# A change to a kernel

A Trainium2 kernel in raw Bass. Each change is traced through the code before it is run; then its result is given, and at the end why.

## The inputs

From the reference program:

~~~python
D_MODEL = 1024
BATCH = 1
SEQ = 256
DEPTH = 2
REL_BUCKETS = 32
REL_MAX_EXACT = 16
REL_MAX_DIST = 128
ATTN_HEADS = 8
GLA_HEADS = 4
GLA_DK = 64
GLA_DV = 128
GLA_RANK = 16
GLA_TAU = 16.0
GLA_CHUNK = 64
SWA_HEADS = ATTN_HEADS
SWA_KV_HEADS = 2
SWA_DH = 64
SWA_WINDOW = 128
MOBA_HEADS = ATTN_HEADS
MOBA_KV_HEADS = 2
MOBA_DH = 128
MOBA_BLOCK = 256
MOBA_TOPK = 3
MOBA_Q_CHUNK = 32
EPS = 1e-6
A_WIDTH = GLA_HEADS * GLA_DV
B_WIDTH = SWA_HEADS * SWA_DH
C_WIDTH = MOBA_HEADS * MOBA_DH
EVEN_WIDTH = A_WIDTH + B_WIDTH
EVEN_SPLITS = (GLA_HEADS * GLA_DK, GLA_HEADS * GLA_DK, A_WIDTH, GLA_RANK, A_WIDTH,
               B_WIDTH, SWA_KV_HEADS * SWA_DH, SWA_KV_HEADS * SWA_DH, B_WIDTH)
EVEN_COLS = 2832
ODD_SPLITS = (C_WIDTH, MOBA_KV_HEADS * MOBA_DH, MOBA_KV_HEADS * MOBA_DH, C_WIDTH)
ODD_COLS = 2560
N_EVEN = (DEPTH + 1) // 2
N_ODD = DEPTH // 2
PLE_DIM = 256
N_EVEN_2 = (DEPTH + 1) // 2
N_ODD_2 = DEPTH // 2
DA_HEADS = 4
DA_HEAD_DIM = 64
ROPE_THETA = 500000.0
def setup_inputs(seed=0):
    out = dict(first_inputs(seed))
    for name, value in second_inputs(seed + 1).items():
        if name != "x":
            out[name + "_2"] = value
    for name, value in third_inputs(seed + 2).items():
        if name != "x":
            out[name + "_3"] = value
    return out
def setup_inputs(seed=0):
    import zlib
    import numpy as np
    out = dict(_drawn_inputs(seed))
    spreads = {}
    factors = {'c_ln_b_2': 2.748,
     'attn_norm_g_3': 2.7,
     'mla_q_norm_g_3': 8.0,
     'mla_kv_norm_g_3': 8.0,
     'ffn_norm_g_3': 4.087,
     'final_norm_g_3': 2.979}
    for name, (base, spread) in spreads.items():
        noise = np.random.default_rng([zlib.crc32(name.encode()), seed]).standard_normal(out[name].shape)
        drawn = base * np.exp(spread * noise) if base else spread * noise
        out[name] = jnp.asarray(drawn.astype(out[name].dtype))
    for name, factor in factors.items():
        out[name] = (out[name] * factor).astype(out[name].dtype)
    return out
~~~

## The kernel

This version passes the check below. Parts that the changes do not touch are left out, as marked.

~~~python
import concourse.bass as bass
from concourse import mybir
F32 = mybir.dt.float32
F32R = mybir.dt.float32r
I32 = mybir.dt.int32
U32 = mybir.dt.uint32
ALU = mybir.AluOpType
ACT = mybir.ActivationFunctionType
AX_X = mybir.AxisListType.X
ENG = mybir.EngineType
ds = bass.ds
P = 128
D = 1024
KT = D // P
SEQ = 256
NT = SEQ // P
META = 16
KEYS3 = META + SEQ
CHUNK = 2048
CW = CHUNK // KT
# ... lines 21 to 32 left out
TWO = (P, P)
# ... lines 34 to 45 left out
    at, table = 0, {}
# ... lines 47 to 50 left out
CONSTS, N_CONST = layout(
    ("ident", P), ("tri", P), ("same", P), ("half", 2), ("tril", P), ("causal", P + SEQ),
# ... lines 53 to 64 left out
        self.chunk = self.again = 0
# ... lines 66 to 68 left out
        other.chunk, other.again = self.chunk, AHEAD + MOE_CHUNKS
        return other
    def tell(self, ins, sem):
        ins.then_inc(sem, 1)
        self.sent[sem.num] = self.sent.get(sem.num, 0) + 1
    def told(self, sem):
        return sem, self.sent[sem.num]
    def next(self, sem, by=1):
        self.passed[sem.num] = self.passed.get(sem.num, 0) + by
        return sem, self.passed[sem.num]
    def step(self, ins):
        self.tell(ins, self.own)
# ... lines 81 to 84 left out
class Flow:
    def __init__(self, nc, name):
# ... lines 87 to 89 left out
        self.high_made, self.split, self.used = sem("high_made"), sem("split"), sem("used")
# ... lines 91 to 97 left out
SIGNALS = (
# ... lines 99 to 101 left out
    "gla_scored half_made heads_a heads_turned heads_v idx_added idx_made index_roped kd_made "
    "ke_made kept ki_copied ki_turned kr_copied kr_turned kv_added left line_stored logged masked masked_l "
    "meta_parts meta_turned mixed meta_cleared mla_roped normed ones_set pair_used out_stored outed p_loaded params parts_high parts_low "
# ... lines 105 to 111 stand in the diff
        def buf(name, shape, dtype=F32):
            return nc.alloc_sbuf_tensor(name, shape, dtype)
        self.ring = buf("ring", [P, RING, CHUNK])
        self.high = buf("high", [P, RING, CHUNK], F32R)
# ... lines 116 to 118 left out
        self.rows = buf("rows", [P, N_ROWS])
        self.wide = buf("wide", [P, 2, D])
        self.h = buf("h", [P, NT, D])
        self.xT = (buf("xT_high", [P, KT, KEYS3], F32R), buf("xT_low", [P, KT, KEYS3], F32R))
# ... lines 123 to 125 left out
        self.mix = buf("mix", [P, NT, D])
# ... lines 127 to 134 left out
        self.ps = nc.alloc_psum_tensor("ps", [P, 8, 512], F32)
# ... lines 136 to 141 left out
        self.main = Flow(nc, "chunk")
# ... lines 143 to 145 left out
    def const(self, name, rows=P):
        at, width = CONSTS[name]
        return self.consts[0:rows, at:at + width]
# ... lines 149 to 151 left out
        at, width = COLS[name]
        return self.cols[:, at:at + width]
    def row(self, name):
        at, width = ROWS[name]
        return self.rows[:, at:at + width]
    def area(self, at, *shape):
        n = 1
        for x in shape:
            n *= x
        v = self.work[:, at:at + n]
        names = "abcd"[:len(shape)]
        return v if len(shape) == 1 else v.rearrange(f"p ({' '.join(names)}) -> p {' '.join(names)}",
                                                     **dict(zip(names, shape)))
# ... lines 165 to 168 left out
    def mix_tile(self, t, rows):
        return self.mix[0:rows, t, :]
def stream_part(k, flow, first, last, offset):
    sp, stream = k.nc.sync, k.a["stream"]
    def load(n, turn):
        for half in range(2):
            if type(turn) is not int or n >= RING:
                sp.wait_ge(flow.split, turn * (2 * RING) + (2 * (n - RING) + half + 1))
# ... lines 177 to 191 left out
def split_high(A, k, flow, c, i=0, halves=(0, 1)):
# ... lines 193 to 199 left out
def split_low(V, k, flow, c, i=0, halves=(0, 1)):
    slot = c % RING
    for half in halves:
        cols = slice(half * HALF, (half + 1) * HALF)
        V.e.wait_ge(flow.high_made, i * (2 * RING) + (2 * c + half + 1))
        V.e.tensor_tensor(k.low[:, slot, cols], k.ring[:, slot, cols], k.high[:, slot, cols].bitcast(F32),
                          ALU.subtract).then_inc(flow.split, 1)
def wait_split(T, flow, c, i=0):
    T.e.wait_ge(flow.split, i * (2 * RING) + (2 * c + 2))
def weights(k, c, lo, n):
    slot = c % RING
    return k.high[:, slot, lo:lo + n], k.low[:, slot, lo:lo + n]
def times(T, out, x, w, start, stop, **more):
    T.e.matmul(out, x[0], w[0], start=start, stop=False, **more)
    T.e.matmul(out, x[0], w[1], start=False, stop=False, **more)
    return T.e.matmul(out, x[1], w[0], start=False, stop=stop, **more)
def high_times(T, out, x, w, start, **more):
    T.e.matmul(out, x[0], w[0], start=start, stop=False, **more)
    T.e.matmul(out, x[0], w[1], start=False, stop=False, **more)
def low_times(T, out, x, w, stop, **more):
    return T.e.matmul(out, x[1], w[0], start=False, stop=stop, **more)
def wait_high(T, k, short=0):
    T.e.wait_ge(k.s["parts_high"], T.passed[k.s["parts_low"].num] - short)
def wait_low(T, k, short=0):
    T.e.wait_ge(k.s["parts_low"], T.passed[k.s["parts_low"].num] - short)
def split_high_next(A, k, c, halves=(0, 1)):
    if c < k.n_chunks + A.again:
        split_high(A, k, k.main, c, 0, halves)
def split_low_next(V, k, c, halves=(0, 1)):
# ... lines 229 to 231 left out
    step = 2 if sum(tiles) <= 256 else 1
    return [range(k0, min(k0 + step, k_tiles)) for k0 in range(0, k_tiles, step)]
def turn_pe(T, k, src, tiles, k_tiles, freed="parts_low", at=0):
    width = sum(tiles)
    banks = turn_banks(tiles, k_tiles)
    for b, ks in enumerate(banks):
        if b >= 4:
            T.e.wait_ge(*T.next(k.s[freed]))
        for n, kt in enumerate(ks):
            col = n * width
            for t, rows in enumerate(tiles):
                ins = T.e.transpose(k.ps[0:P, at + b % 4, col:col + rows], src(t, rows)[:, kt * P:(kt + 1) * P],
                                    k.const("ident", rows)[:, 0:rows])
                col += rows
        T.tell(ins, k.s["turned"])
    T.next(k.s[freed], min(4, len(banks)))
def gain_of(k, gain, kt):
    if gain in ("first", "third"):
        at = 8 * ("first", "third").index(gain) + kt
        return k.both_gains[:, at:at + 1]
    return 1.0 if gain is None else k.col(gain, kt)
def turn_act(A, k, tiles, k_tiles, high, gain=None, at=0, k0=0):
    width = sum(tiles)
    for b, ks in enumerate(turn_banks(tiles, k_tiles)):
        A.e.wait_ge(*A.next(k.s["turned"]))
        for n, kt in enumerate(ks):
            g = gain_of(k, gain, k0 + kt)
            ins = A.e.activation(high[:, kt, 0:width], k.ps[:, at + b % 4, n * width:(n + 1) * width], ACT.Copy,
                                 scale=g)
        A.tell(ins, k.s["parts_high"])
def turn_dve(V, k, tiles, k_tiles, dst, gain=None, at=0, k0=0):
    width = sum(tiles)
    high, low = dst
    for b, ks in enumerate(turn_banks(tiles, k_tiles)):
        V.e.wait_ge(*V.next(k.s["parts_high"]))
        for n, kt in enumerate(ks):
            g = gain_of(k, gain, k0 + kt)
            ins = V.e.scalar_tensor_tensor(low[:, kt, 0:width], k.ps[:, at + b % 4, n * width:(n + 1) * width], g,
                                           high[:, kt, 0:width].bitcast(F32), ALU.mult, ALU.subtract)
        V.tell(ins, k.s["parts_low"])
def parts_made(T, k):
    T.e.wait_ge(k.s["parts_low"], T.passed[k.s["parts_low"].num])
def preload(A, k, func):
    A.e.activation(k.small[0:1, 218:219], k.small[0:1, 216:217], func)
def newton(V, k, out, var, scratch, done=None):
# ... lines 277 to 300 left out
        kt = 2 * b + n
        ins = T.e.transpose(k.ps[:, 4 + b, (n * NT + t) * P:(n * NT + t + 1) * P], k.h[:, t, kt * P:(kt + 1) * P],
                            k.const("ident"))
    return ins
def turn_pair(T, k, b, turned="turned"):
    turn_columns(T, k, b, 0)
    T.tell(turn_columns(T, k, b, 1), k.s[turned])
def turn_first(T, k, turned="turned"):
    turn_pair(T, k, 0, turned)
    turn_pair(T, k, 1, turned)
def turn_last(T, k, t, turned="turned"):
    for b in (2, 3):
        ins = turn_columns(T, k, b, t)
# ... lines 314 to 316 left out
    turn_dve(V, k, TWO, 4, k.xT, gain, at=4)
def turn_last_dve(V, k, gain):
    turn_dve(V, k, TWO, 4, tuple(part[:, 4:8, :] for part in k.xT), gain, at=6, k0=4)
def first_products(T, k, sem, bank):
    c = T.chunk
    high, low = k.xT
# ... lines 323 to 327 left out
        for kt in kts:
            high_times(*terms(t, kt), t == 0 and kt == 0, skip_group_check=True)
    def low_products(t, kts):
        for kt in kts:
# ... lines 332 to 340 left out
    T.e.wait_ge(k.main.split, 2 * c + 1)
# ... lines 342 to 367 left out
    high, low = k.xT
# ... lines 369 to 388 left out
        ins = meta_products_pe(T, k, c, range(KT))
# ... lines 390 to 394 left out
        ins = A.e.activation(k.work[:, SCR + t * 512:SCR + (t + 1) * 512], k.h[:, t, cols], ACT.Square,
                             accum_out=squares_of(k, 0)[:, 2 * half + t:2 * half + t + 1])
# ... lines 397 to 409 left out
def deferred_act(A, k, gain, sem, first, last, twice=False, start=False):
    turn_act(A, k, TWO, 4, k.xT[0], gain, at=4)
# ... lines 412 to 441 left out
def scale_twice_dve(V, k, ahead=None):
# ... lines 443 to 445 left out
        ins = V.e.tensor_tensor(gained[:, t, :], k.h[:, t, :], k.wide[:, 0, :], ALU.mult)
# ... lines 447 to 465 left out
    at = WIDE_ROWS.index(name)
# ... lines 467 to 486 left out
def meta_products_pe(T, k, c, kts):
    for kt in kts:
        w = weights(k, c, kt * CW, CW)
        T.e.matmul(k.ps[0:3 * META, 2, 0:CW], k.metaT[:, kt, :], w[0], start=(kt == 0), stop=False,
                   skip_group_check=True)
        ins = T.e.matmul(k.ps[0:META, 2, 0:CW], k.metaT[:, kt, 0:META], w[1], start=False, stop=(kt == KT - 1),
                         skip_group_check=True)
    return ins
def meta_sum_dve(V, k, n, mat, width=CW):
    prm = Third(k).prm[:, mat:mat + width]
    V.e.wait_ge(*V.next(k.s["meta_wide"]))
    V.tell(V.e.tensor_tensor(prm, prm, k.ps[0:META, 2, 0:width], ALU.add), k.s["meta_sum"])
def meta_pe(T, k):
    T.e.wait_ge(*T.next(k.s["normed"]))
    for kt in range(KT):
        ins = T.e.transpose(k.ps[:, 7, kt * META:(kt + 1) * META], meta_of(k)[:, kt * P:(kt + 1) * P],
                            k.const("ident", META)[:, 0:META])
# ... lines 504 to 506 left out
    high, low = k.metaT[:, :, 0:META], k.metaT[:, :, 2 * META:3 * META]
# ... lines 508 to 517 left out
class Round:
# ... lines 519 to 525 left out
        self.bank, self.turned = k.ps[:, 4 + par, :], k.ps[:, 6 + par, 0:2 * P]
# ... lines 527 to 529 left out
    def count(self):
# ... lines 531 to 544 left out
def dense_pe(T, k, u):
    high, low = k.xT
# ... lines 547 to 549 left out
    def products(f, c, m, kts):
        for kt in kts:
            ins = times(T, k.ps[:, 4 + f, m * SEQ:(m + 1) * SEQ], weights(k, c, kt * CW + m * P, P),
                        (high[:, kt, 0:SEQ], low[:, kt, 0:SEQ]), m == 0 and kt == 0, kt == KT - 1,
                        skip_group_check=True)
        return ins
    def high_products(m, kts):
        for kt in kts:
# ... lines 558 to 561 left out
        for kt in kts:
# ... lines 563 to 565 left out
    def first():
        T.e.wait_ge(flow.split, 2 * c0 + 1)
# ... lines 568 to 615 left out
        ins = T.e.matmul(k.ps[:, 6, t * P:(t + 1) * P], k.const("tril")[:, P - 1:P].to_broadcast([P, P]),
                         scale_rows(k)[1][:, t, :], start=True, stop=True)
# ... lines 618 to 636 left out
        T.tell(sums(1, t, 0, c, stop=True), k.s["ffn_made"])
    sums(0, 0, 1, c)
    T.tell(sums(1, 0, 1, c, stop=True), k.s["ffn_made"])
# ... lines 640 to 647 left out
def skip_split(A, k, flow, c, i=0):
    if type(i) is not int or c < k.n_chunks + A.again:
        split_high(A, k, flow, c, i)
def skip_split_low(V, k, flow, c, i=0):
# ... lines 652 to 655 left out
    places, sums, (high, low) = hidden_of(k)
# ... lines 657 to 685 left out
    places, sums, (high, low) = hidden_of(k)
# ... lines 687 to 699 left out
        ins = V.e.tensor_scalar(diagonal[:, t, :], k.const("ident"), scale_of(k)[:, t:t + 1], None, ALU.mult)
# ... lines 701 to 737 left out
    rows = dst.shape[0]
# ... lines 739 to 753 left out
        self.jobs, self.banks = jobs, banks
# ... lines 755 to 770 left out
def heads_made_first(T, k, jobs, n):
    T.e.wait_ge(k.s["heads_v"], jobs.base["heads_v"] + (n + 1) // 2)
    if n > 1:
        T.e.wait_ge(k.s["heads_a"], jobs.base["heads_a"] + n // 2)
# ... lines 775 to 783 left out
def jobs_dve(V, k, jobs, banks, part):
    for n in part:
        turned = V.next(k.s["heads_turned"])
        if n % 2 == 0:
            V.e.wait_ge(*turned)
            V.tell(V.e.tensor_copy(*job_copy(k, banks, n, jobs[n])), k.s["heads_v"])
# ... lines 790 to 799 left out
        self.at, self.all = (0, keys[0]), sum(keys)
# ... lines 801 to 821 left out
        bank, at = self.outs[h % 2]
        return k.ps[:, bank, at:at + NT * self.dv]
def step_pe(T, k, a, s):
    ident = k.const("ident")
# ... lines 826 to 853 left out
        bank, at = a.prob[h % 2]
# ... lines 855 to 876 left out
        ins = A.e.activation(L, L, ACT.Exp, bias=nmax[:, s, t:t + 1], accum_out=total[:, s, t:t + 1])
    A.tell(ins, k.s["soft"])
def spread_act(A, k, a, s):
    h = s - 1
    if not 0 <= h < a.heads:
        return
    bank, at = a.prob[h % 2]
    A.e.wait_ge(*A.next(k.s["probs_turned"]))
    if h >= 2:
        A.e.wait_ge(*A.next(k.s["weighed"]))
    ins = A.e.copy(k.probT[:, h % 2, 0:3, :].rearrange("p b w -> p (b w)"), k.ps[:, bank, at:at + 3 * P])
    if a.meta:
        ins = A.e.copy(k.probM[0:META, h % 2, :, :].rearrange("p b w -> p (b w)"), a.meta_rows(k))
    A.tell(ins, k.s["spread"])
    if h == a.heads - 1:
        A.next(k.s["weighed"], 2)
def mask_dve(V, k, a, s):
    nmax, total, extra = stats(k)
    if s >= a.heads:
        return
    V.e.wait_ge(*V.next(k.s["scored"]))
    if s >= 2:
        V.e.wait_ge(*V.next(k.s["probs_turned"]))
    V.tell(V.e.scalar_tensor_tensor(a.logits(k, s), a.scores(k, s), a.scale, a.bias(s), ALU.mult, ALU.add),
           k.s["masked_l"])
    V.e.wait_ge(*V.told(k.s["masked_l"]))
    if a.sink is not None:
        V.e.wait_ge(*V.next(k.s["sunk"]))
    for t in range(NT):
        ins = V.e.tensor_reduce(nmax[:, s, t:t + 1], a.row_of(k, s, t), AX_X, ALU.max, negate=True)
    V.tell(ins, k.s["topped"])
    if s == a.heads - 1:
        V.next(k.s["probs_turned"], 2)
# ... lines 910 to 920 left out
        ins = V.e.tensor_tensor(a.out(h), got, total[:, h, :].unsqueeze(2).to_broadcast([P, NT, a.dv]), ALU.mult)
# ... lines 922 to 977 left out
        ins = T.e.matmul(k.ps[0:8, 6 + kind, 0:BIAS], k.small[0:33, 192:200], bucket[:, kind, 0:BIAS],
                         start=True, stop=True)
    T.tell(ins, k.s["bias_made"])
def bias_vectors_act(A, k):
    A.e.wait_ge(*A.next(k.s["bias_made"]))
    line = k.mix[0:8, 0, 0:2 * BIAS].rearrange("p (b w) -> p b w", b=2)
# ... lines 984 to 992 left out
def bias_of(k):
    return k.area(6144, 8, BIAS)
# ... lines 995 to 1000 left out
def chunk_pe(T, k, m, tiles, after=None, within=None, bank=None):
    c = T.chunk
    high, low = k.xT
    wait_split(T, k.main, c)
    if m >= 2:
        evac = T.next(k.s["evac"])
        if bank is None:
            T.e.wait_ge(*evac)
    for t, rows in enumerate(tiles):
        if t == NT:
            T.e.wait_ge(*T.next(k.s["meta_sum"]))
            ins = meta_products_pe(T, k, c, range(KT))
        else:
            out = k.ps[0:rows, m % 2 if bank is None else bank, t * CW:(t + 1) * CW]
        for kt in range(KT if t < NT else 0):
# ... lines 1016 to 1018 left out
            ins = times(T, out, x, weights(k, c, kt * CW, CW), kt == 0, kt == KT - 1)
# ... lines 1020 to 1024 left out
def evac_act(A, k, dst, m, func=None, at=None, r=None, bank=None):
    A.e.wait_ge(k.main.used, A.chunk + 1)
    got = k.ps[:, m % 2 if bank is None else bank, :].rearrange("p (t w) -> p t w", t=NT)
    at = m * CW if at is None else at
    if r is None:
        ins = A.e.activation(dst[:, :, at:at + CW], got, func or ACT.Copy)
    else:
        for t in range(NT):
# ... lines 1033 to 1041 stand in the diff
            T.e.wait_ge(*T.next(k.s["added"]))
# ... lines 1043 to 1049 stand in the diff
            high_times(*terms(kt), kt == 0)
        wait_low(T, k, 1 - part)
        for kt in pair:
            ins = low_times(*terms(kt), kt == 3)
# ... lines 1054 to 1060 stand in the diff
    if n == 7 and part == 1:
        T.next(k.s["added"], 3)
def half_dve(V, k, n):
# ... lines 1064 to 1070 left out
def last_halves_pe(T, k, router=False, fresh=True):
    added = k.s["added"]
    for n in (4, 5, 6):
        for part in range(2):
            half_pe(T, k, n, part, fresh and n == 4)
# ... lines 1076 to 1081 left out
    for part in range(2):
        half_pe(T, k, 7, part)
# ... lines 1084 to 1113 left out
class Even:
    def __init__(self, k):
# ... lines 1116 to 1118 left out
        self.qeT, self.keT = k.area(0, 2, SEQ), k.area(512, 2, SEQ)
        self.kd, self.g, self.qe, self.ke = (k.area(at, NT, 256) for at in (1024, 1536, 2048, 2560))
        self.state = k.area(3072, 3, 2 * P)
        self.up, self.downT = k.work[0:16, 4608:4864], k.work[0:16, 4864:5120]
        self.attT = k.area(5120, 4, NT, P)
# ... lines 1124 to 1127 left out
        self.down_parts = tuple(part[:, 0:128].rearrange("p (k c) -> p k c", k=KT) for part in k.smallT)
        self.z, self.b, self.b_last = (k.ps[:, n, :].rearrange("p (t w) -> p t w", t=NT) for n in (3, 4, 5))
        self.jobs = head_pairs(lambda t: self.qe[:, t, :], 0, self.qeT) + \
# ... lines 1131 to 1139 left out
    def swa(self, k):
# ... lines 1141 to 1145 left out
        return Steps(
# ... lines 1147 to 1149 left out
            lambda n: bias[:, head(n), :], lambda n: k.mix[:, :, 512 + head(n) * 64:512 + (head(n) + 1) * 64], 64,
            (6, 7), ((3, 0), (4, 0)), ((3, 384), (4, 384)), sink=lambda n: sinks[:, head(n):head(n) + 1], paired=True)
EVEN_BANKS, SWA_BANKS = (2, 3), (5, 2)
# ... lines 1153 to 1158 left out
    c, (high, low) = T.chunk, k.xT
    wait_split(T, k.main, c)
    evac = T.next(k.s["evac"])
# ... lines 1162 to 1167 left out
        for kt in range(4 * half, 4 * half + 4):
# ... lines 1169 to 1177 left out
    at, got = EVEN_GATES[m], k.ps[:, even_bank(m), :].rearrange("p (t w) -> p t w", t=NT)
    for t in range(NT):
        ins = A.e.activation(g.pr[:, t, at:at + CW], got[:, t, :], ACT.Tanh, scale=half_scale(k)[:, t:t + 1])
# ... lines 1181 to 1183 left out
def gate_dve(V, k, g, m):
    at, got = EVEN_GATES[m], k.ps[:, even_bank(m), :].rearrange("p (t w) -> p t w", t=NT)
    V.e.wait_ge(*V.next(k.s["tanh_made"]))
    gate = g.pr[:, :, at:at + CW]
    V.e.scalar_tensor_tensor(gate, gate, 1.0, got, ALU.add, ALU.mult).then_inc(k.s["evac"], 1)
# ... lines 1189 to 1192 left out
    for kt in range(KT):
        w = tuple(part[:, kt, :] for part in g.down_parts)
        ins = times(T, k.ps[0:16, 2, 0:SEQ], w, (k.xT[0][:, kt, 0:SEQ], k.xT[1][:, kt, 0:SEQ]), kt == 0, kt == KT - 1)
# ... lines 1196 to 1199 left out
        ins = T.e.matmul(k.ps[:, 3, t * 256:(t + 1) * 256], g.downT[:, t * P:(t + 1) * P], g.up, start=True, stop=True)
# ... lines 1201 to 1206 left out
        for pair in range(2):
# ... lines 1208 to 1240 left out
def even_pe(T, k):
# ... lines 1242 to 1270 left out
    jobs = Jobs(T, k, g.swa_jobs, SWA_BANKS)
# ... lines 1272 to 1296 left out
    for n in range(8):
        half_pe(T, k, n // 2, n % 2, n < 2)
        if n == 4:
            T.e.wait_ge(*T.next(k.s["evac"], 2))
            T.e.wait_ge(*T.next(k.s["swa_gated"]))
            turn_pe(T, k, lambda t, rows: k.mix[:, t, 512:1024], TWO, 4, at=5)
    last_halves_pe(T, k)
def even_act(A, k):
# ... lines 1305 to 1308 left out
    evac_act(A, k, g.pr, 0, r=r)
# ... lines 1310 to 1313 left out
    A.e.wait_ge(*A.next(s["z_scaled"]))
# ... lines 1315 to 1375 left out
def even_dve(V, k):
# ... lines 1377 to 1383 left out
    V.e.wait_ge(*V.next(s["z_made"]))
# ... lines 1385 to 1453 left out
    for n in range(2, 10):
        mask_dve(V, k, a, n)
# ... lines 1456 to 1470 left out
    turn_dve(V, k, TWO, 4, k.xT, at=1)
    gate_dve(V, k, g, 10)
    V.e.wait_ge(*V.told(s["outed"]))
    for half in range(2):
        V.e.wait_ge(s["evac"], evac + 10 + half)
        for t in range(NT):
            rows = k.mix[:, t, 512 + half * CW:512 + (half + 1) * CW]
            ins = V.e.scalar_tensor_tensor(rows, rows, half_scale(k)[:, t:t + 1],
                                           g.pr[:, t, 1536 + half * CW:1536 + (half + 1) * CW], ALU.mult, ALU.mult)
    V.tell(ins, s["swa_gated"])
# ... lines 1481 to 1483 left out
    turn_dve(V, k, TWO, 4, tuple(part[:, 4:8, :] for part in k.xT), at=5)
# ... lines 1485 to 1489 left out
class Odd:
    def __init__(self, k):
        self.pr = pr = k.tokens(0, 2560)
        self.qT, self.kT = k.area(3072, 8, SEQ), k.area(5120, 2, SEQ)
        self.jobs = two_heads(lambda t: pr[:, t, :], 1024, P, self.kT) + \
            two_heads(lambda t: pr[:, t, :], 1536, P, self.qT)
    def steps(self, k):
        bias, pr = bias_of(k), self.pr
        return Steps(
            8, (P, SEQ), lambda h, t: self.qT[:, h, t * P:(t + 1) * P], lambda h: self.kT[:, h // 4, :],
            lambda h, b: pr[:, b, 1280 + (h // 4) * P:1280 + (h // 4 + 1) * P], [(0, P), (P, P)], P ** -0.5,
            lambda h: bias[:, h, :], lambda h: k.mix[:, :, h * P:(h + 1) * P], P,
            (3, 4), ((5, 0), (6, 0)), ((7, 0), (7, 256)), gate=lambda h: pr[:, :, h * P:(h + 1) * P])
ODD_BANKS = (2, 3)
def odd_pe(T, k):
    o = Odd(k)
    a = o.steps(k)
    jobs = Jobs(T, k, o.jobs, (2,))
# ... lines 1508 to 1511 left out
    def after6(t):
        if t == 0:
            T.e.wait_ge(k.s["evac"], k_evac)
            jobs.pe(T, k, range(1))
    chunk_pe(T, k, 6, TWO, after6)
    def turn_heads(m):
        T.e.wait_ge(k.s["evac"], k_evac + m - 5)
        jobs.pe(T, k, range(m - 6, m - 5))
    def after(m, t):
        if t == 0:
            if m == 7:
                T.e.wait_ge(*T.next(k.s["bias_loaded"], 32))
            heads_made_first(T, k, jobs, m - 5)
# ... lines 1525 to 1530 left out
    jobs.pe(T, k, range(4, 5))
    T.e.wait_ge(k.s["outed"], T.passed[k.s["outed"].num] + 1)
    turn_pe(T, k, k.mix_tile, TWO, 4)
    heads_made(T, k)
    step_pe(T, k, a, 6)
    parts_made(T, k)
    half_pe(T, k, 0, 0)
    half_pe(T, k, 0, 1)
    step_pe(T, k, a, 7)
    half_pe(T, k, 1, 0)
    half_pe(T, k, 1, 1)
    step_pe(T, k, a, 8)
    half_pe(T, k, 2, 0)
# ... lines 1544 to 1552 stand in the diff
    a = o.steps(k)
    c0, r = A.chunk, scale_of(k)
    for m in range(4):
# ... lines 1556 to 1564 left out
    jobs_act(A, k, o.jobs, (2,), range(1))
    evac_act(A, k, o.pr, 6, r=r)
    for m in (7, 8, 9):
        split_high_next(A, k, c0 + m + 2, (0,))
        jobs_act(A, k, o.jobs, (2,), range(m - 6, m - 5))
        spread_act(A, k, a, 2 * (m - 7))
# ... lines 1571 to 1573 left out
        spread_act(A, k, a, 2 * (m - 7) + 1)
        exp_act(A, k, a, 2 * (m - 7) + 1)
    jobs_act(A, k, o.jobs, (2,), range(4, 5))
    turn_act(A, k, TWO, 4, k.xT[0])
    split_high_next(A, k, c0 + 12, (0,))
    spread_act(A, k, a, 6)
    exp_act(A, k, a, 6)
    split_high_next(A, k, c0 + 12, (1,))
    spread_act(A, k, a, 7)
    exp_act(A, k, a, 7)
    spread_act(A, k, a, 8)
    split_high_next(A, k, c0 + 13)
    A.chunk += 2
    turn_act(A, k, TWO, 4, k.xT[0][:, 4:8, :], at=3)
# ... lines 1588 to 1590 left out
def odd_dve(V, k):
# ... lines 1592 to 1599 left out
    jobs_dve(V, k, o.jobs, (2,), range(1))
    V.e.wait_ge(*V.next(k.s["bias_loaded"], 32))
    for m in (7, 8, 9):
# ... lines 1603 to 1613 stand in the diff
        mask_dve(V, k, a, s)
        out_dve(V, k, a, s)
        if s in (6, 7):
# ... lines 1617 to 1622 left out
    turn_dve(V, k, TWO, 4, tuple(part[:, 4:8, :] for part in k.xT), at=3)
# ... lines 1624 to 1747 left out
MIXER_BANKS = (3, 4, 5, 6)
# ... lines 1749 to 1761 left out
def mixer_pe(T, k):
# ... lines 1763 to 1767 left out
    jobs = Jobs(T, k, m.jobs, MIXER_BANKS)
# ... lines 1769 to 1955 left out
def ple_act(A, k, gain, twice=False):
# ... lines 1957 to 1965 left out
    def pair(b):
# ... lines 1967 to 1998 left out
def ple_dve(V, k, gain):
# ... lines 2000 to 2013 left out
    def pair(b):
# ... lines 2015 to 2068 left out
def spatial_act(A, k):
# ... lines 2070 to 2102 left out
    turn_act(A, k, TWO, 4, k.xT[0], at=2)
    split_high_next(A, k, c0 + 10)
    turn_act(A, k, TWO, 4, k.xT[0][:, 4:8, :], at=4)
# ... lines 2106 to 2108 left out
def spatial_dve(V, k):
# ... lines 2110 to 2128 left out
    V.step(V.e.tensor_tensor(wsT, wsT, k.const("tril").unsqueeze(1).to_broadcast([P, 8, P]), ALU.mult))
# ... lines 2130 to 2139 left out
    def groups(pair):
        V.e.wait_ge(*V.next(k.s["gated_mm"]))
        V.e.wait_ge(k.s["evac"], evac + 5 + pair)
        for g in (2 * pair, 2 * pair + 1):
            cols = slice(g * P, (g + 1) * P)
            ins = V.e.scalar_tensor_tensor(k.mix[:, :, cols], group_out(k, g).rearrange("p (t c) -> p t c", t=NT),
# ... lines 2146 to 2151 left out
    turn_dve(V, k, TWO, 4, k.xT, at=2)
# ... lines 2153 to 2157 left out
    turn_dve(V, k, TWO, 4, tuple(part[:, 4:8, :] for part in k.xT), at=4)
# ... lines 2159 to 2170 left out
class Route:
    def __init__(self, k):
        at = [MOE]
        def area(*shape):
            v = k.area(at[0], *shape)
            at[0] += shape[0] * (shape[1] if len(shape) == 2 else 1)
            return v
        self.rw, self.lg, self.top = area(KT, 8), area(NT, 8), area(NT, 8)
        self.idx, self.idf = area(NT, 8).bitcast(U32), area(NT, 8)
        self.gates, self.place, self.place2, self.chosen = area(NT, 8), area(NT, 9), area(NT, 9), area(NT, 8)
        self.pick, self.most, self.ones = area(NT, 8), area(2), area(P)
# ... lines 2182 to 2187 stand in the diff
    xs = Route(k).xs
    A.e.wait_ge(k.s["heads_turned"], A.next(k.s["heads_turned"], 2)[1] - 1)
    for n in range(2):
        kt = 4 * half + n
        ins = A.e.activation(xs[:, kt, :], k.ps[:, 4 + 2 * half, n * SEQ:(n + 1) * SEQ], ACT.Copy,
                             scale=k.col("ffn1", kt))
    A.tell(ins, k.s["xs_act"])
def router_operand_dve(V, k, half):
    xs = Route(k).xs
    V.e.wait_ge(*V.next(k.s["heads_turned"], 2))
    for n in range(2):
        kt = 4 * half + 2 + n
        ins = V.e.tensor_scalar(xs[:, kt, :], k.ps[:, 5 + 2 * half, n * SEQ:(n + 1) * SEQ], k.col("ffn1", kt), None,
                                ALU.mult)
    V.tell(ins, k.s["xs_dve"])
# ... lines 2203 to 2213 stand in the diff
    turn_last(T, k, 1, "heads_turned")
    T.e.wait_ge(*T.next(s["router_loaded"], 16))
    T.e.wait_ge(*T.next(s["xs_act"]))
    T.e.wait_ge(*T.next(s["xs_dve"]))
    scores(range(4))
# ... lines 2219 to 2230 stand in the diff
    A.e.dma_start(r.rw, k.a["router_w_2"][0].rearrange("(k p) e -> p k e", p=P)).then_inc(s["router_loaded"], 16)
    router_operand_act(A, k, 0)
    A.e.wait_ge(s["added"], A.passed[s["added"].num] + 6)
# ... lines 2234 to 2241 left out
    for t in range(NT):
        ins = A.e.activation(k.mix[:, t, :], k.h[:, t, :], ACT.Copy, scale=scale_of(k)[:, t:t + 1])
# ... lines 2244 to 2247 left out
def route_dve(V, k):
    r, ps, s, sm = Route(k), k.ps, k.s, k.small
    experts = k.const("experts")
    V.e.memset(r.ones, 1.0)
# ... lines 2252 to 2258 stand in the diff
    V.join()
    for t in range(NT):
        V.step(V.e.max_index(r.idx[:, t, :], r.top[:, t, :], r.lg[:, t, :]))
# ... lines 2262 to 2319 left out
class Moe:
    def __init__(self, k):
        self.sel, self.spread = k.area(1024, NT, P), k.spread
        self.weighted = k.area(4096, NEXP * NT, P)
# ... lines 2324 to 2327 left out
        self.slots = k.const("slots")
# ... lines 2329 to 2334 left out
def slot_tokens(k, u):
    return tuple(part[:, :, u * SLOTS:(u + 1) * SLOTS] for part in k.xT)
def by_half(rows, half):
    return rows[:, 4 * half:4 * half + 4, :]
def out_parts(k, e, half):
    return tuple(by_half(part, half) for part in slot_tokens(k, e % 2))
# ... lines 2341 to 2346 left out
def moe_pe(T, k, flow, c0, u0, read=None):
    m, ps, kept = Moe(k), k.ps, (NEXP - 1 if T.again else 0)
    ident = k.const("ident")
# ... lines 2350 to 2391 left out
    def turn(g):
        T.e.wait_ge(flow.acted, g.count())
# ... lines 2394 to 2396 left out
    def down(g, c, i, last=False):
        wait_split(T, flow, c, i)
        T.e.wait_ge(flow.act_low, g.count())
# ... lines 2400 to 2402 left out
        for f, half in order:
            ins = times(T, ps[:, 2 * (g.e % 2) + half, :], tuple(part[:, f * P:(f + 1) * P] for part in g.parts),
                        weights(k, c, f * D + half * 512, 512), g.first and f == 0, g.last and f == 1,
                        skip_group_check=True)
# ... lines 2407 to 2452 left out
    for e in SUMMED:
        for half in range(2):
            made = T.next(flow.part_low)[1]
            for n, part in enumerate(out_parts(k, e, half)):
                T.e.wait_ge((flow.part_high, flow.part_low)[n], made)
                for t in range(NT):
                    ins = T.e.matmul(token_sums(k, half, t), m.spread[:, e, t * P:(t + 1) * P], part,
                                     start=(e == SUMMED[0] and n == 0), stop=(e == SUMMED[1] and n == 1),
                                     skip_group_check=True)
# ... lines 2462 to 2466 left out
def moe_act(A, k, flow, c0, u0, read=None):
# ... lines 2468 to 2486 left out
    def parts(g):
        A.e.wait_ge(flow.act_turned, g.count())
# ... lines 2489 to 2533 left out
def moe_dve(V, k, flow, c0, u0, gates, place, read=None):
# ... lines 2535 to 2581 left out
    def activate(g):
        V.e.wait_ge(flow.silu, g.count())
        V.e.tensor_tensor(g.act, g.hidden[:, 1, :], g.silu, ALU.mult).then_inc(flow.acted, 1)
    def parts(g):
        V.e.wait_ge(flow.act_high, g.count())
# ... lines 2587 to 2638 left out
def moe_again_pe(T, k):
    T.e.wait_ge(*T.next(k.main.moe_added, 4))
    ident = k.const("ident")
    T.e.transpose(k.ps[:, 4, 0:P], ident, ident).then_inc(k.main.used, AHEAD)
# ... lines 2643 to 2720 left out
class Third:
# ... lines 2722 to 2757 left out
    def dsa(self, k):
# ... lines 2759 to 2769 left out
JOB_BANKS, INDEX_JOB_BANKS, INDEX_BANKS, MLA_BANKS, DSA_BANKS = (3, 4, 5), (0, 6), (6, 7, 0), (3, 4, 5), (3, 4)
# ... lines 2771 to 2839 left out
def small_hn(k):
    scratch = k.mix[:, :, :].rearrange("p t d -> p (t d)")
# ... lines 2842 to 2844 left out
def small_norm_act(A, k, b3):
# ... lines 2846 to 2848 left out
    A.e.wait_ge(k.s["meta_sum"], 1)
# ... lines 2850 to 2870 left out
def ukv_pe(T, k, b3):
    c = T.chunk
    wait_split(T, k.main, c)
    for n in range(4):
        for t in range(NT):
            x = tuple(part[:, 0, t * P:(t + 1) * P] for part in b3.ckvT)
            ins = times(T, k.ps[:, 3 + n, t * CW:(t + 1) * CW], x, weights(k, c, n * CW, CW), True, True)
        T.tell(ins, k.s["small_made"])
    T.e.wait_ge(k.s["evac"], T.passed[k.s["evac"].num] + 2)
    T.e.wait_ge(k.s["meta_sum"], 2)
    for n in range(2):
        x = tuple(part[:, 0, 2 * P:KEYS3] for part in b3.ckvT)
        ins = times(T, meta_kv(k, n), x, weights(k, c, n * 512, 512), True, True)
# ... lines 2884 to 2887 left out
def uq_pe(T, k, b3, part):
    c = T.chunk
    wait_split(T, k.main, c)
    def terms(n, t, kt):
        x = tuple(part[:, kt, t * P:(t + 1) * P] for part in b3.cqT)
        return T, k.ps[:, 3 + n, t * CW:(t + 1) * CW], x, weights(k, c, kt * 768 + n * CW, CW)
    for n in part:
        if n == 0:
            wait_high(T, k)
            for t in range(NT):
                for kt in range(2):
                    high_times(*terms(n, t, kt), t == 0 and kt == 0, skip_group_check=True)
            wait_low(T, k)
        for t in range(NT):
            for kt in range(2):
                if n == 0:
                    ins = low_times(*terms(n, t, kt), kt == 1, skip_group_check=True)
# ... lines 2905 to 2910 left out
def between_pe(T, k, b3, mla, dsa):
    c, evac = T.chunk, k.s["evac"]
    high, low = k.xT
    def products(t, rows, kts):
        out = k.ps[0:rows, 1, t * CW:(t + 1) * CW]
        for kt in kts:
            x = (high[:, kt, t * P:t * P + rows], low[:, kt, t * P:t * P + rows])
            ins = times(T, out, x, weights(k, c, kt * CW, CW), kt == 0, kt == KT - 1)
# ... lines 2919 to 2923 left out
    T.tell(products(1, P, range(KT)), k.s["values_made"])
    step_pe(T, k, mla, 8)
    T.e.wait_ge(k.s["masked_l"], T.passed[k.s["masked_l"].num] + len(mla.score))
    T.e.wait_ge(*T.next(k.s["pool_roped"]))
    jobs = Jobs(T, k, b3.dsa_jobs, DSA_BANKS)
# ... lines 2929 to 2939 stand in the diff
    step_pe(T, k, dsa, 1)
    T.chunk += 1
def block3_pe(T, k):
    b3 = Third(k)
    first_pairs_pe(T, k, THREE)
    chunk_pe(T, k, 1, TWO)
# ... lines 2946 to 2949 left out
    turn_pe(T, k, lambda t, rows: hn[t][0:rows, :], THREE, 1, at=3)
    chunk_pe(T, k, 4, THREE)
    parts_made(T, k)
    ukv_pe(T, k, b3)
    turn_pe(T, k, lambda t, rows: hn[3 + t], TWO, 2, at=1)
# ... lines 2955 to 2962 left out
    for rows, src in ((META, b3.meta_rows[:, 160:224]), (P, b3.pr[:, 0, 160:224]), (P, b3.pr[:, 1, 160:224])):
        ins = T.e.transpose(k.ps[0:64, INDEX_JOB_BANKS[0], at:at + P], src, k.const("ident"))
# ... lines 2965 to 2971 left out
    def after5(t):
# ... lines 2973 to 2979 left out
        if t == 2:
# ... lines 2981 to 2983 left out
            for rows, src in ((META, b3.meta_rows[:, 128:160]), (P, b3.pr[:, 0, 128:160]), (P, b3.pr[:, 1, 128:160])):
                ins = T.e.transpose(k.ps[0:32, 6, at:at + P], src, k.const("ident"))
# ... lines 2986 to 2988 left out
    mla, dsa = b3.mla(k), b3.dsa(k)
# ... lines 2990 to 2992 left out
            T.e.wait_ge(*T.next(k.s["kr_copied"]))
        step_pe(T, k, mla, t)
    chunk_pe(T, k, 6, TWO, after6)
# ... lines 2996 to 3012 stand in the diff
    b3 = Third(k)
    c0 = A.chunk
# ... lines 3015 to 3024 left out
    turn_act(A, k, THREE, 1, b3.ckvT[0], "kv3", at=3)
# ... lines 3026 to 3028 left out
    for n in range(4):
        cols = slice(n * CW, (n + 1) * CW)
        A.e.wait_ge(*A.next(k.s["small_made"]))
        A.tell(A.e.copy(b3.kv[:, 0:NT, cols], k.ps[:, 3 + n, :].rearrange("p (t w) -> p t w", t=NT)), k.s["small_out"])
    turn_act(A, k, TWO, 2, b3.cqT[0], "q3", at=1)
# ... lines 3034 to 3040 left out
    for n in range(3):
        cols = slice(n * CW, (n + 1) * CW)
# ... lines 3043 to 3055 left out
    mla, dsa = b3.mla(k), b3.dsa(k)
    def step(s):
        exp_act(A, k, mla, s)
        spread_act(A, k, mla, s)
# ... lines 3060 to 3078 left out
    A.e.wait_ge(*A.next(k.s["values_made"]))
    for t in range(NT):
        ins = A.e.activation(b3.pr[:, t, 9 * CW:10 * CW], k.ps[:, 1, t * CW:(t + 1) * CW], ACT.Copy,
                             scale=scale_of(k)[:, t:t + 1])
    A.tell(ins, k.s["values_out"])
# ... lines 3084 to 3095 stand in the diff
                split_high_next(A, k, c0 + 14 + n // 2, (part,))
            spread_act(A, k, dsa, 2 + 2 * n + part)
            exp_act(A, k, dsa, 2 + 2 * n + part)
    A.chunk += 2
    turn_act(A, k, TWO, 4, k.xT[0][:, 4:8, :], at=3)
# ... lines 3101 to 3119 left out
def block3_dve(V, k):
# ... lines 3121 to 3131 left out
    turn_dve(V, k, THREE, 1, b3.ckvT, "kv3", at=3)
# ... lines 3133 to 3139 left out
    turn_dve(V, k, TWO, 2, b3.cqT, "q3", at=1)
    jobs_dve(V, k, b3.index_jobs, INDEX_JOB_BANKS, range(2))
# ... lines 3142 to 3153 left out
    jobs_dve(V, k, b3.mla_jobs, MLA_BANKS, range(12))
    mla, dsa = b3.mla(k), b3.dsa(k)
    for s in range(10):
        mask_dve(V, k, mla, s)
# ... lines 3158 to 3163 left out
        if s == 9:
            jobs_dve(V, k, b3.dsa_jobs, DSA_BANKS, range(6))
        out_dve(V, k, mla, s)
# ... lines 3167 to 3174 stand in the diff
            mask_dve(V, k, dsa, 2 + 2 * n + part)
            out_dve(V, k, dsa, 2 + 2 * n + part)
            if n % 2 == 1:
# ... lines 3178 to 3180 left out
    turn_dve(V, k, TWO, 4, tuple(part[:, 4:8, :] for part in k.xT), at=3)
# ... lines 3182 to 3198 left out
def gathers_pool(G, k, turn):
# ... lines 3200 to 3205 left out
    for e in range(first, NEXP):
# ... lines 3207 to 3215 left out
        G.e.dma_start(k.mix[:, e % 2, :], k.slot_rows[at:at + SLOTS, :]).then_inc(k.rows_gathered[e % 2], 16)
# ... lines 3217 to 3225 left out
def clear_rows_pool(G, k):
    zero = k.mix[:, 1, :]
# ... lines 3228 to 3234 left out
def scatter_pool(G, k):
# ... lines 3236 to 3239 left out
    for n in range(2 * NT):
        G.e.indirect_dma_start(k.slot_rows, bass.IndirectOffsetOnAxis(ap=r.slot_index[:, n:n + 1], axis=0),
                               k.mix[:, n % NT, :], None).then_inc(k.s["scattered"], 16)
# ... lines 3243 to 3250 left out
def block3_pool(G, k):
# ... lines 3252 to 3262 left out
    G.e.wait_ge(k.s["meta_sum"], 1)
# ... lines 3264 to 3274 left out
    G.e.wait_ge(k.s["meta_sum"], 3)
# ... lines 3276 to 3506 left out
~~~

## The check

Each version is built for the chip and then run in the instruction-level simulator with its race detector on. The run must end, and the outputs must be finite and agree with the reference within bounds. A version can fail by a data race, a semaphore race, a deadlock, NaN or inf, wrong values, a read of memory that it has not written, or a refusal by the build. The simulator fills memory that was never written with NaN and refuses most reads of bytes that still belong to an earlier tile. The race detector takes semaphore waits and drains, with what follows from them, as order. Queue order serves between TensorE's matmuls and transposes, except in the row-tile case below; on another engine it does not order a compute instruction's write after an earlier compute instruction's read, whatever the distance. It also counts as data races, when nothing orders them, two engines on one PSUM bank and 32-partition quadrant, reads included; two matmuls from different row tiles of one tiling mode into one bank and quadrant; and two Pool instructions in which different Q7 cores both read or both write the same 16 partitions, the cores being counted from each operand's start partition. A wait on an engine's compute instruction covers its earlier compute instructions. Most reads of SBUF or PSUM bytes last written under another tensor's name are refused, padding included.

## Change 1, to the kernel above

~~~diff
--- before.py
+++ after.py
@@ -105,7 +105,7 @@
     "plain pool_roped probs_turned placed prod prod_out qk_roped ranked rank_rows reduced relu_made root route_made routed router_loaded "
     "expert_stored zero_stored rows_stored0 rows_stored1 scale_spread scaled scored small_made small_out soft spatial_done spatial_loaded "
     "spread squared states sunk summed topped turned units_read var_made var_sq weighed wsn_ready x_first x_last "
-    "meta_wide meta_sum tanh_made swa_gated values_made values_out xs_act xs_dve z_made z_scaled").split()
+    "meta_wide meta_sum tanh_made swa_gated lgt_made route_turned values_made values_out xs_act xs_dve z_made z_scaled").split()
 class Kernel:
     def __init__(self, nc, args, out):
         self.nc, self.a, self.out = nc, args, out
@@ -1033,9 +1033,10 @@
             ins = A.e.activation(dst[:, t, at:at + CW], got[:, t, :], func or ACT.Copy, scale=r[:, t:t + 1])
     A.tell(ins, k.s["evac"])
     A.chunk += 1
-def half_pe(T, k, n, part, fresh=False):
+def half_pe(T, k, n, part, fresh=False, pair=None):
     c, t, bank = T.chunk, n % NT, n % 3
     high, low = k.xT
+    pair = pair or range(2 * part, 2 * part + 2)
     if part == 0:
         wait_split(T, k.main, c)
         if n >= 3:
@@ -1043,7 +1044,6 @@
     def terms(kt):
         at = 4 * (n // 4) + kt
         return T, k.ps[:, bank, :], tuple(half[:, at, t * P:(t + 1) * P] for half in k.xT), weights(k, c, kt * 512, 512)
-    pair = range(2 * part, 2 * part + 2)
     if fresh:
         wait_high(T, k, 1 - part)
         for kt in pair:
@@ -1054,7 +1054,7 @@
     else:
         for kt in pair:
             ins = times(*terms(kt), kt == 0, kt == 3)
-    if part == 1:
+    if 3 in pair:
         T.tell(ins, k.s["half_made"] if t == 0 else k.main.used)
         if t == NT - 1:
             T.chunk += 1
@@ -1544,9 +1544,10 @@
     half_pe(T, k, 2, 1)
     step_pe(T, k, a, 9)
     half_pe(T, k, 3, 0)
+    half_pe(T, k, 3, 1, pair=(2,))
     attended(T, k)
     turn_pe(T, k, lambda t, rows: k.mix[:, t, 512:1024], TWO, 4, at=3)
-    half_pe(T, k, 3, 1)
+    half_pe(T, k, 3, 1, pair=(3,))
     last_halves_pe(T, k)
 def odd_act(A, k):
     o = Odd(k)
@@ -1603,11 +1604,14 @@
         jobs_dve(V, k, o.jobs, (2,), range(m - 6, m - 5))
         for part in range(2):
             s = 2 * (m - 7) + part
-            mask_dve(V, k, a, s)
+            if s < 5:
+                mask_dve(V, k, a, s)
             V.e.wait_ge(k.s["evac"], evac + 4)
             out_dve(V, k, a, s)
+            if s == 5:
+                mask_dve(V, k, a, s)
+                jobs_dve(V, k, o.jobs, (2,), range(4, 5))
             split_low_next(V, k, c0 + m + 2, (part,))
-    jobs_dve(V, k, o.jobs, (2,), range(4, 5))
     turn_dve(V, k, TWO, 4, k.xT)
     V.chunk = c0 + 10
     for s in (6, 7, 8, 9):
@@ -2182,6 +2186,7 @@
         self.hot, self.slot, self.off, self.row = area(2 * NT, 8), area(2 * NT), area(2 * NT), area(2 * NT)
         self.row_index, self.slot_index = area(2 * NT).bitcast(U32), area(2 * NT).bitcast(U32)
         self.under, self.place_in = area(2 * NT), area(2 * NT)
+        self.lgT = area(SEQ)[0:8, :]
         self.more = self.most[:, 1:2].bitcast(I32)
         self.xs = k.proj[:, 0:KT * SEQ].rearrange("p (k s) -> p k s", k=KT)
 def router_operand_act(A, k, half):
@@ -2203,11 +2208,13 @@
 def route_pe(T, k):
     r, ps, s = Route(k), k.ps, k.s
     def scores(kts):
-        for t in range(NT):
-            for kt in kts:
-                ins = T.e.matmul(ps[:, 3, t * 8:(t + 1) * 8], r.xs[:, kt, t * P:(t + 1) * P], r.rw[:, kt, :],
-                                 start=(t == 0 and kt == 0), stop=(kt == KT - 1), skip_group_check=True)
+        for kt in kts:
+            ins = T.e.matmul(ps[0:8, 3, 0:SEQ], r.rw[:, kt, :], r.xs[:, kt, :], start=(kt == 0), stop=(kt == KT - 1))
         return ins
+    def unread(count):
+        high, weight = k.xT[0], weights(k, T.chunk, 0, CW)[0]
+        for n in range(count):
+            T.e.matmul(ps[:, 2, 0:CW], high[:, 0, 0:P], weight, start=True, stop=True)
     T.e.wait_ge(s["added"], T.passed[s["added"].num] - 1)
     turn_last(T, k, 0, "heads_turned")
     T.e.wait_ge(s["added"], T.passed[s["added"].num])
@@ -2219,12 +2226,21 @@
     T.e.wait_ge(*T.next(s["xs_act"]))
     T.e.wait_ge(*T.next(s["xs_dve"]))
     T.tell(scores(range(4, 8)), s["route_made"])
+    wait_split(T, k.main, T.chunk)
+    unread(6)
+    T.e.wait_ge(*T.next(s["lgt_made"]))
+    for t in range(NT):
+        ins = T.e.transpose(ps[:, 3, SEQ + t * 8:SEQ + (t + 1) * 8], r.lgT[:, t * P:(t + 1) * P],
+                            k.const("ident", 8)[:, 0:8])
+    T.tell(ins, s["route_turned"])
+    unread(15)
     T.e.wait_ge(*T.next(s["chosen_made"]))
     T.e.matmul(ps[:, 0, 0:16], k.const("upto"), r.chosen.rearrange("p t e -> p (t e)"), start=True, stop=True)
     T.tell(T.e.matmul(ps[:, 0, 8:16], r.ones, r.chosen[:, 0, :], start=False, stop=True, skip_group_check=True),
            s["counted"])
     T.e.matmul(ps[:, 1, 0:8], r.ones, r.chosen[:, 0, :], start=True, stop=False)
     T.tell(T.e.matmul(ps[:, 1, 0:8], r.ones, r.chosen[:, 1, :], start=False, stop=True), s["counted"])
+    unread(5)
     T.e.wait_ge(*T.next(s["normed"]))
 def route_act(A, k):
     r, s = Route(k), k.s
@@ -2252,7 +2268,9 @@
     V.step(V.e.memset(r.place, 0.0))
     scale_h_dve(V, k)
     V.e.wait_ge(*V.next(s["route_made"]))
-    V.step(V.e.tensor_copy(r.lg, ps[:, 3, 0:16].rearrange("p (t e) -> p t e", t=NT)))
+    V.tell(V.e.tensor_copy(r.lgT, ps[0:8, 3, 0:SEQ]), s["lgt_made"])
+    V.e.wait_ge(*V.next(s["route_turned"]))
+    V.step(V.e.tensor_copy(r.lg, ps[:, 3, SEQ:SEQ + 16].rearrange("p (t e) -> p t e", t=NT)))
     V.join()
     for t in range(NT):
         V.step(V.e.max(r.top[:, t, :], r.lg[:, t, :]))
@@ -2929,11 +2947,12 @@
     jobs.pe(T, k, range(2))
     step_pe(T, k, mla, 9)
     jobs.pe(T, k, range(2, 6))
+    T.e.wait_ge(*T.next(evac))
+    T.e.wait_ge(*T.next(k.s["meta_sum"]))
+    meta_products_pe(T, k, c, range(3))
     heads_made(T, k)
     step_pe(T, k, dsa, 0)
-    T.e.wait_ge(*T.next(evac))
-    T.e.wait_ge(*T.next(k.s["meta_sum"]))
-    T.tell(meta_products_pe(T, k, c, range(KT)), k.main.used)
+    T.tell(meta_products_pe(T, k, c, range(3, KT)), k.main.used)
     attended(T, k)
     T.e.wait_ge(*T.next(k.s["values_out"]))
     turn_pe(T, k, k.mix_tile, TWO, 4)
@@ -2996,17 +3015,15 @@
     chunk_pe(T, k, 7, TWO, lambda t: step_pe(T, k, mla, 2 + t))
     chunk_pe(T, k, 8, THREE, lambda t: step_pe(T, k, mla, 4 + t))
     between_pe(T, k, b3, mla, dsa)
-    parts_made(T, k)
     for n in range(4):
         for part in range(2):
-            if (n, part) != (3, 1):
-                half_pe(T, k, n, part)
+            half_pe(T, k, n, part, n == 0, pair=(2,) if (n, part) == (3, 1) else None)
             if (n, part) == (0, 0):
                 T.e.wait_ge(*T.next(k.s["meta_sum"]))
             step_pe(T, k, dsa, 2 + 2 * n + part)
     attended(T, k)
     turn_pe(T, k, lambda t, rows: k.mix[:, t, 512:1024], TWO, 4, at=3)
-    half_pe(T, k, 3, 1)
+    half_pe(T, k, 3, 1, pair=(3,))
     last_halves_pe(T, k)
     dense_pe(T, k, last_layer(T))
 def block3_act(A, k):
@@ -3084,12 +3101,12 @@
     step(8)
     jobs_act(A, k, b3.dsa_jobs, DSA_BANKS, range(6))
     exp_act(A, k, dsa, 0)
+    turn_act(A, k, TWO, 4, k.xT[0])
     A.e.wait_ge(k.main.used, A.chunk + 1)
     A.tell(A.e.copy(b3.prm[:, 992:992 + CW], k.ps[2 * META:3 * META, 2, 0:CW]), k.s["meta_wide"])
     A.chunk += 1
-    turn_act(A, k, TWO, 4, k.xT[0])
+    spread_act(A, k, dsa, 1)
     exp_act(A, k, dsa, 1)
-    spread_act(A, k, dsa, 1)
     for n in range(4):
         for part in range(2):
             if n % 2 == 1:
@@ -3167,8 +3184,8 @@
     V.chunk = c0 + 12
     V.join()
     mask_dve(V, k, dsa, 0)
+    mask_dve(V, k, dsa, 1)
     turn_dve(V, k, TWO, 4, k.xT)
-    mask_dve(V, k, dsa, 1)
     meta_sum_dve(V, k, 4, 992)
     for n in range(4):
         for part in range(2):
~~~

### Trace

1. The hunks in order.
- SIGNALS: adds `lgt_made` and `route_turned`.
- `half_pe`: takes a `pair`, and the tell now hangs on `3 in pair`.
- `odd_pe`: kt 2 of half 3 moves before `attended`; kt 3 stays after the turn. Bank 0.
- `odd_dve`: at s = 5 the mask follows `out_dve`, and job 4's copy moves ahead of the split of (c0+11, half 1).
- `Route`: `lgT`, 256 more columns of `work`, 8 partitions.
- `route_pe`: scores become [8, 256] in bank 3, then two transposes into bank 3 columns 256:272; `unread` matmuls go to bank 2, reading `xT[0]` and the high weights.
- `route_dve`: copies to `lgT`, waits, copies to `lg`.
- `between_pe`: the meta products (bank 2) are split 3 + 5 around `step_pe(dsa, 0)`.
- `block3_pe`: `parts_made` is removed, n == 0 is fresh, and half 3 is split.
- `block3_act`: `turn_act` moves before the `meta_wide` copy, and spread 1 before exp 1.
- `block3_dve`: mask 1 moves before `turn_dve`.

2. `half_pe`. With the default pair, part 1 is range(2, 4), so `3 in pair` holds exactly where `part == 1` did. For n = 3, pair (2,) tells nothing and advances no chunk; pair (3,) gives stop at kt 3, tells `main.used` (t = 1) and steps the chunk. One tell and one step in all. `T.next(k.s["added"], 3)` is bound to n == 7, which is called once per part. The counts agree.

3. `odd_pe`. Can kt 2 run before its operand exists? `parts_made(T, k)` stands before `half_pe(T, k, 0, 0)`, so parts 0..3 are whole. Bank 0 is accumulated while the later transposes use banks 3 and 4 (`at=3`); no clearing of bank 0's bits comes between.

4. `odd_dve`, s = 5. `mask_dve` and `out_dve` each wait on TensorE. Does `out_dve(5)` need `mask_dve(5)`? Step 5 finishes an earlier head, whose exp and spread come from earlier masks; the body of `step_pe` is left out, but nothing printed makes that head depend on logits 5. Job 4 is transposed after chunk 9, which needs split c0+9, not c0+11, so delaying split (c0+11, 1) makes no printed cycle. The masks keep the order 0..4, 5, 6, so their `next` counts are unchanged.

5. Router products. Stationary `r.rw[:, kt, :]` is [128, 8], moving `r.xs[:, kt, :]` is [128, 256], and the output is ps[0:8, 3, 0:256], 1 KiB in one bank. kt 0 starts and kt 7 stops across the two calls. VectorE waits `route_made`, copies to `lgT` and tells `lgt_made`; TensorE waits for it before the transposes [8, 128] -> [128, 8]. So bank 3 is not written while VectorE reads it, and `lgT` is written under its own `work` view before it is read. `route_turned` orders the second copy. Shapes, values and counts fit. The size of `work` and the value of `MOE` are left out, so the 1 KiB per partition of growth cannot be totalled.

6. `unread`. Bank 2 was last read by VectorE for half 5. `T.e.wait_ge(s["added"], T.passed[s["added"].num])` precedes it and covers halves through 7. `xT[0]` column block 0 was filled by the earlier turn, and router operands go to `xs`, not `xT`. `wait_split` guards the weights. Where that chunk's split stands on the other queues is left out. The results are never read.

7. `between_pe`. The waits on `evac` and `meta_sum` move along with the first products, ahead of them. Bank 2's accumulation has start at kt 0 and stop at kt 7, and the steps between use other banks (`DSA_BANKS` is 3 and 4). `main.used` is told before `turn_pe`, so ScalarE's delayed `meta_wide` copy is satisfiable. For the cycle question: VectorE's mask 1 waits on the `scored` of head 1, which TensorE tells in `step_pe(T, k, dsa, 0)`, before `turn_pe`; and `turn_pe` needs no `parts_low`, since two banks take no `b >= 4` wait. No cycle shows.

8. `block3_pe`, removed `parts_made`. That call waited for `parts_low` in full. What replaces it for n = 0, part 0 is `wait_high(T, k, 1)`, then high products, and only then `wait_low(T, k, 1)`. Question: is the destination bank free at the high products?
- `turn_pe(T, k, k.mix_tile, TWO, 4)` has at = 0, width 256, step 2, hence two banks: kt 0,1 in bank 0 and kt 2,3 in bank 1.
- `turn_act` reads bank 0 and tells `parts_high`.
- `turn_dve` waits on that same `parts_high`, then reads `k.ps[:, at + b % 4, ...]`, again bank 0, to form `low`, and tells `parts_low`.
- `half_pe(0, 0)` has `bank = n % 3` = 0 and writes `k.ps[:, 0, :]` with start at kt 0.

With L the `parts_low` count passed after the turn, TensorE goes on at `parts_high` >= L-1. That increment covers ScalarE's read of bank 0 only. VectorE's read of bank 0 is covered by `parts_low` >= L-1, which is waited after two kt of high products have been written.

9. Can another wait close it? Between `turn_pe` and `half_pe(0, 0)` TensorE runs only `step_pe(dsa, 1)` and `wait_split`; the `n >= 3` wait does not apply. VectorE's queue is now mask 0, mask 1, `turn_dve`, `meta_sum_dve`, so TensorE would have to wait on something told by or after `turn_dve`. The halves start at chunk c0+12 (`V.chunk = c0 + 12`). No split stands between that line and `turn_dve`, and after it the printed ScalarE splits are already c0+14; so the c0+12 split precedes `turn_dve` and orders nothing here. The `meta_sum` wait comes only after part (0, 0). `step_pe`'s body is left out, but mask 1, ahead of `turn_dve`, takes its `scored` from step 0, and step 1's partners are the probabilities and the earlier masks.

10. The move of mask 1 makes the overlap worse: VectorE reaches `turn_dve` only after mask 1, while ScalarE may have told `parts_high` long before. TensorE may thus overwrite bank 0 before VectorE reads it. The even block's fresh path differs: its turn is at = 1 (banks 1, 2) while half 0 writes bank 0. `last_halves_pe` with fresh n = 4 writes bank 1 while its turn sits in banks 3, 4. Only the new use has turn bank equal to half bank.

11. The rest of block 3. Half 1 writes bank 1 after part (0, 1) waited `parts_low` in full, so bank 1 is free. Half 2 writes bank 2 after the `meta_sum` wait. Spread 1 before exp 1 needs probabilities 0, whose exp comes earlier.

12. Weighing. The routing change and the odd reorder trace clean where printed; the unseen `work` size is a lesser risk. The fault met is in block 3: a TensorE write of bank 0 on all quadrants with no order against VectorE's read of the same bytes. The Trainium skill's PSUM page says a matmul write and a VectorE read of one bank and quadrant at once is a collision. Wrong `low` parts could follow, but the detector should report the missing order first. Forecast: a data race on PSUM bank 0.

Verdict before the run: it fails with a data race (chance of passing: 4 in 100).

### Result

The version failed with a data race.

~~~text
PsumBankConflict: PSUM bank conflict (core 0): PE WRITE(ps) and the earlier DVE READ(ps) both use PSUM bank 0, partitions 0-31, and nothing orders them: the earlier instruction is DVE instruction #1775 and engine PE is only synchronized with DVE instructions through #1770.
Prior Instruction I-20513 : DVE TensorScalarPtr out=[dt.float32r@xT_low_set+272:[[2176, 128], [1, 256]]] in=[dt.float32@ps_set+256:[[4096, 128], [1, 256]], 1, dt.float32@xT_high_set+272:[[2176, 128], [1, 256]]] op0=AluOpType.mult reverse0=False op1=AluOpType.subtract reverse1=False apply_transpose=False is_tensor_scalar_addr=False is_scalar_tensor_tensor=True is_tensor_tensor_scan=False negate_second_output=False  update:S[parts_low]++1
Current Instruction I-7888 :  PE Matmult wait:S[parts_high]>=51 out=[dt.float32@ps_set:[[4096, 128], [1, 512]]] in=[dt.float32r@high_set+2048:[[6144, 128], [1, 512]], dt.float32r@xT_high_set:[[2176, 128], [1, 128]]] start_tensor_calc=True stop_tensor_calc=False tile_size=(128, 128) tile_position=(0, 0) 
~~~

## Trying a fix

Step 8 found it. The Matmult waiting for `parts_high` >= 51 is the first high product of half 0, writing bank 0; DVE #1775 is the kt 1 read at `ps_set+256`, which tells `parts_low`. PE knows DVE only through #1770, so `parts_low` less one must come first.

~~~diff
--- before.py
+++ after.py
@@ -3016,4 +3016,5 @@
     chunk_pe(T, k, 8, THREE, lambda t: step_pe(T, k, mla, 4 + t))
     between_pe(T, k, b3, mla, dsa)
+    wait_low(T, k, 1)
     for n in range(4):
         for part in range(2):
~~~

`wait_low(T, k, 1)` covers both VectorE reads of bank 0, while the second pair's high products may still precede its low parts. Part (0, 1) waits for the full count before half 1 writes bank 1. Mask 1 needs head 1's scores, issued before this wait, so no cycle shows. No count or space changes. The left-out `step_pe` body and faults later in block 3 are the remaining, smaller risks. Chance of passing: 88 in 100.

The patched version passed the check.

The run confirms that one wait on the first low tell closes the race, with the other hunks in place. The patched version was not run on a chip. It cures the fault and keeps the change, but gives up one overlap: the first pair's high products no longer start before its low parts, so the `wait_low` inside part (0, 0) adds nothing. The second pair keeps its early start. No hunk was tested alone.

## Why change 1 failed

The deciding rule is that two engines may not use one PSUM bank and quadrant unordered, reads included. It comes from the check's description and the Trainium skill's PSUM page. Before the change, the full wait in `parts_made` held TensorE until VectorE had read both turn banks. That page measures such overlap as a hardware error on trn2, so on a chip the run would end with error status 1004 if the two accesses overlapped in time.

The trace in hindsight. The forecast before the run was right, and step 8 decided it. The printed 51 is its L-1, so L is 52.

One bank pair is false as a general statement. Step 10 says of `last_halves_pe` that "its turn sits in banks 3, 4", which holds for the odd block and block 3 (`at=3`), but the even block's second turn is printed with `at=5`, banks 5 and 6. Its half 4 still writes bank 1, so the forecast is untouched. Step 9 left `step_pe`'s body open; the message settles that nothing there ordered TensorE past #1770.

Step 7 supports "the steps between use other banks" with `DSA_BANKS`, which are the banks of the jobs; the banks of `step_pe` come from `dsa`, which is left out. Step 4's account of step 5 and step 10's "Only the new use" also rest on left-out lines, and step 10's "worse" was not run apart. The failing run does not clear the hunks as a whole; the routing and odd-block hunks are cleared by the patched version, which passed with them.

To carry over. When a full wait is replaced by one on the first of two readers so that matmuls can start early, check that their output bank and quadrants are not ones which the second reader still has to read, unless another wait puts that read first.
